# A change to a kernel

A Trainium2 kernel in raw Bass. Each change is traced through the code before it is run; then its result is given, and at the end why.

## The inputs

From the reference program:

~~~python
D_MODEL = 1024
BATCH = 1
SEQ = 512
DEPTH = 1
D_MIX = D_MODEL
ATTN_HEAD_DIM = 64
ATTN_HEADS = (D_MIX // 2) // ATTN_HEAD_DIM
ATTN_KV_HEADS = 2
ATTN_WIDTH = ATTN_HEADS * ATTN_HEAD_DIM
ATTN_KV_WIDTH = ATTN_KV_HEADS * ATTN_HEAD_DIM
WINDOW = 128
BLOCK = 128
ROPE_THETA = 10000.0
GLA_HEADS = 4
GLA_WIDTH = D_MIX - ATTN_WIDTH
GLA_DV = GLA_WIDTH // GLA_HEADS
GLA_DK = GLA_DV // 2
GLA_QK_WIDTH = GLA_HEADS * GLA_DK
GLA_GATE_RANK = 16
GLA_GATE_TAU = 16.0
GLA_CHUNK = 64
D_FF = 2816
PLE_DIM = 256
EPS = 1e-6
IN_SIZES = (ATTN_WIDTH, ATTN_KV_WIDTH, ATTN_KV_WIDTH,
            GLA_QK_WIDTH, GLA_QK_WIDTH, GLA_WIDTH, GLA_GATE_RANK, GLA_WIDTH)
D_IN = sum(IN_SIZES)
DEPTH_2 = 2
CHUNK = 64
Q_BLOCK = 128
ROPE_THETA_2 = 500000.0
ROPE_FRACTION = 4
NORM_EPS = 1e-6
N_MIXERS = 2
DIFF_HEAD_DIM = 64
DIFF_HEADS = D_MODEL // (2 * DIFF_HEAD_DIM)
DIFF_V_DIM = 2 * DIFF_HEAD_DIM
DSA_HEAD_DIM = 64
DSA_HEADS = D_MODEL // DSA_HEAD_DIM
DSA_Q_RANK = D_MODEL // 4
def setup_inputs(seed=0):
    out = dict(first_inputs(seed))
    for name, value in second_inputs(seed + 1).items():
        if name != "x":
            out[name + "_2"] = value
    return out
def setup_inputs(seed=0):
    import zlib
    import numpy as np
    out = dict(_drawn_inputs(seed))
    spreads = {}
    factors = {'q_norm': 7.131,
     'k_norm': 6.378,
     'attn_sinks': 7.237,
     'gla_b_gate': 2.745,
     'ple_gate_norm': 4.716,
     'norm_mix_2': 2.681,
     'norm_mlp_2': 2.733,
     'diff_q_norm_2': 5.074,
     'diff_k_norm_2': 5.011,
     'diff_lam_k1_2': 6.801,
     'diff_subln_2': 4.07,
     'dsa_cq_norm_2': 7.723,
     'dsa_q_norm_2': 8.0,
     'dsa_k_norm_2': 8.0}
    for name, (base, spread) in spreads.items():
        noise = np.random.default_rng([zlib.crc32(name.encode()), seed]).standard_normal(out[name].shape)
        drawn = base * np.exp(spread * noise) if base else spread * noise
        out[name] = __import__('jax').numpy.asarray(drawn.astype(out[name].dtype))
    for name, factor in factors.items():
        out[name] = (out[name] * factor).astype(out[name].dtype)
    return out
~~~

## The kernel

This version passes the check below. Parts that the changes do not touch are left out, as marked.

~~~python
from contextlib import ExitStack
import math
import numpy as np
import concourse.bass as bass
from concourse import mybir
F32 = mybir.dt.float32
F32R = mybir.dt.float32r
BF16 = mybir.dt.bfloat16
I32 = mybir.dt.int32
U8 = mybir.dt.uint8
ALU = mybir.AluOpType
ACT = mybir.ActivationFunctionType
AX = mybir.AxisListType
P = 128
D = 1024
S = 512
KT = D // P
NT = S // P
BC = 256
EPS = 1e-6
BIG = 1e30
# ... lines 22 to 77 left out
    at, n = {}, 0
# ... lines 79 to 96 left out
def program(nc, io, out):
    at = plan()
    NB = at["end"]
    ctx = ExitStack()
    with ctx:
# ... lines 102 to 104 left out
        def sem(name):
            if name not in sems:
                sems[name] = ctx.enter_context(nc.semaphore(name))
            return sems[name]
        x_res = sb("x_res", [P, KT, S])
        w_raw = sb("w_raw", [P, 2, KT * BC])
        w_hi = sb("w_hi", [P, 2, KT * BC], F32R)
        w_lo = sb("w_lo", [P, 2, KT * BC], F32R)
# ... lines 113 to 115 left out
        KB = KT * S * 4
# ... lines 117 to 124 left out
        xg2_hi, xg2_lo, h2_hi, h2_lo, free_x2, free_h2 = h_hi, h_lo, xg_hi, xg_lo, free_h, free_x
        level = alias("level", [P, 8, P], U8, 2 * KB + 14 * S * 4)
        wgu = alias("wgu", [16, 256], F32, 2 * KB + 15 * S * 4)
        rstd = alias("rstd", [P, S], F32, 4 * KB)
# ... lines 129 to 131 left out
        buf_c = sb("buf_c", [P, 2, S])
# ... lines 133 to 146 left out
        kmask = nc.alloc_sbuf_tensor_at("kmask", [P, NT - 1, 2 * S], BF16, offset=arena_at + 8192 * 4)
# ... lines 148 to 174 left out
        PACK = {"dq": 0, "dk": 2, "qi": 4, "kx": 5, "sq": 6, "sk": 8}
# ... lines 176 to 181 left out
        def wait_lo(e, c, j=0):
            e.wait_ge(sem("lo_done"), 2 * j + (c + 1))
        def load(e, c, j, src, nk=KT, cols=BC):
            if c >= 2 or not isinstance(j, int):
                e.wait_ge(sem("lo_done"), 2 * j + (c - 1))
            dst = w_raw[:, c % 2, :].rearrange("p (k f) -> p k f", f=BC)[:, 0:nk, 0:cols]
            e.dma_start(dst, src).then_inc(sem(f"landed{c % 2}"), 16)
        def used(c):
            if c == at["dsa"] + 3:
                return 2 * 2 * BC
            return KT * BC
        def hi(e, c, j=0):
            if c >= NB:
                return
            e.wait_ge(sem(f"landed{c % 2}"), 16 * j + 16 * (c // 2 + 1))
            if c >= 2:
                e.wait_ge(sem("pe_blk"), 2 * j + (c - 1))
            n = used(c)
            e.activation(w_hi[:, c % 2, 0:n], w_raw[:, c % 2, 0:n], ACT.Copy).then_inc(sem("hi_done"), 1)
        def lo(e, c, j=0):
            if c >= NB:
                return
            e.wait_ge(sem("hi_done"), 2 * j + (c + 1))
            n = used(c)
            e.tensor_tensor(w_lo[:, c % 2, 0:n], w_raw[:, c % 2, 0:n], w_hi[:, c % 2, 0:n].bitcast(F32),
                            ALU.subtract).then_inc(sem("lo_done"), 1)
# ... lines 208 to 225 left out
        k2 = arena[:, 0:4096].rearrange("p (k t) -> p k t", t=S)
        v2 = arena[:, 4096:8192].rearrange("p (n f) -> p n f", n=NT)
        q2 = free_h2[:, 0:KT, :]
        qi = arena[:, 8192:10240].rearrange("p (k t) -> p k t", t=S)
        ki = arena[:, 10240:10752]
        cq_hi, cq_lo = h2_lo[:, 0:2, :], h2_lo[:, 2:4, :]
        cq = free_h2[:, 0:2, :]
        kw = free_h2[:, 2, :]
        index_score = [None, free_h2[:, 13, :], free_h2[:, 12, :], rstd[:]]
        p0 = [b[:, :, :] for b in (buf_c, buf_d)]
        pt0 = [b[:, :, :] for b in (buf_a, buf_b)]
        sq_sq = v2.rearrange("p n f -> p (n f)").rearrange("p (k t) -> p k t", t=S)
        def bank0(h):
            return psum[:, 6 - 2 * h:8 - 2 * h, :]
        def heads8(v):
            return v.rearrange("p c (g k) -> p (c g) k", k=P)
        emb_sum, emb_rms, pos_row = sig[:, 0, :], sig[:, 1, :], sig[0:1, 2, :]
# ... lines 243 to 251 left out
        ql = [free_h[:, 15, :], buf_c[:, 0, :], buf_c[:, 1, :], free_x[:, 12, :], free_x[:, 15, :], cos_t[:, :],
# ... lines 253 to 264 left out
        first_mask, band_mask, chunk_mask = mask_bf[:, 0:512], mask_bf[:, 256:512], mask_bf[:, 512:640]
        widx = sm[:, 32:64].rearrange("p (n h) -> p n h", n=NT)
        no_sinks = sm[:, 88:96]
        top8 = sm[:, 80:88]
        GN = {
# ... lines 270 to 273 left out
            "dk": dict(tiles=[(k2[:, t, :], k2[:, t, :], t, gains[:, G_DK:G_DK + 1]) for t in range(KT)], sel=0,
                       pairs=[k2[:, 2 * i:2 * i + 2, :] for i in range(4)]),
            "kx": dict(tiles=[(kw, ki, 0, None)], pairs=[kw.unsqueeze(1)], sel=0),
            "sk": dict(tiles=[(k2[:, t, :], k2[:, t, :], t, gains[:, G_SK:G_SK + 1]) for t in range(KT)], sel=0,
                       pairs=[k2[:, 2 * i:2 * i + 2, :] for i in range(4)]),
# ... lines 279 to 286 left out
        def squares(name, i):
            if name == "sq":
                return GN[name]["pairs"][i]
            return (buf_a, buf_b, buf_c, sq)[i] if name == "sub" else sq
# ... lines 291 to 303 left out
        def _(sp):
# ... lines 305 to 309 left out
            def row(r, src):
# ... lines 311 to 391 left out
            def load_proj():
                c = at["proj"]
                sp.wait_ge(sem("lo_done"), c - 1)
                sp.dma_start(w_raw[:, c % 2, :].rearrange("p (k f) -> p k f", k=2),
                             rows(io["ple_w_proj"][0], 0, 2)).then_inc(sem(f"landed{c % 2}"), 16)
            ffn("ffn2", GROUPS1, io["ffn2_w_gate"][0], io["ffn2_w_up"][0], io["ffn2_w_down"][0], between=load_proj)
            plain("gate", io["ple_w_gate"][0], 4)
            def gather(r, name, z, i):
                if name == "sq":
                    sp.wait_ge(*((sem("up_copied"), 7) if i == 0 else (sem("evac"), at["dsa"] + 8)))
# ... lines 402 to 433 left out
            def load2(c, w, cols):
                sp.wait_ge(sem("lo_done"), c - 1)
                sp.dma_start(w_raw[:, c % 2, 0:2 * cols].rearrange("p (k f) -> p k f", k=2),
                             rows(w, 0, 2)).then_inc(sem(f"landed{c % 2}"), 16)
# ... lines 438 to 443 left out
            sp.wait_ge(sem("evac"), c + 4)
# ... lines 445 to 480 left out
        def _(pe):
# ... lines 482 to 487 left out
            def begin(c, j=0):
                wait_lo(pe, c, j)
                if c >= 2 or not isinstance(j, int):
                    pe.wait_ge(sem("evac"), 2 * j + (c - 1))
# ... lines 492 to 505 left out
            def tok_part(c, m, width, per_bank, after=None, a=(xg_hi, xg_lo), mid=None):
                for t in range(NT):
                    dst = two(c, m + t // per_bank)[:, (t % per_bank) * width:(t % per_bank + 1) * width]
                    ts = slice(t * P, (t + 1) * P)
# ... lines 510 to 621 left out
            pe.wait_ge(sem("evac"), c + 4)
# ... lines 623 to 677 left out
            pe.wait_ge(sem("evac"), c + 10)
# ... lines 679 to 837 left out
            def pairs_attention(name, dsa, early=False):
# ... lines 839 to 841 left out
                def scores(u):
# ... lines 843 to 846 left out
                    if dsa:
                        if g == 0:
                            pe.wait_ge(sem("kmask_done"), n)
                        if u < 2:
                            pe.wait_ge(sem("evac"), c + 11 + u)
# ... lines 852 to 904 left out
                if dsa:
# ... lines 906 to 913 left out
            pe.wait_ge(sem("evac"), c + 12)
# ... lines 915 to 924 left out
            c = at["dsa"]
            def dots(n, heads):
                for hh in heads:
                    u = 8 * (n - 1) + hh
                    if u == 0:
                        pe.wait_ge(*turned_back(PACK["qi"]))
                        pe.wait_ge(*turned_back(PACK["kx"]))
                        pe.wait_ge(sem("kswap"), 48)
                    if u >= 2:
                        pe.wait_ge(sem("dot_relu"), u - 1)
                    hs = slice(HD * (hh % 2), HD * (hh % 2) + HD)
                    mm(bank[6 + u % 2][:, 0:(n + 1) * P], qi[hs, hh // 2, n * P:(n + 1) * P],
                       ki[hs, 0:(n + 1) * P]).then_inc(sem("dots"), 1)
            def up(c, n_tiles, width, after=None):
                begin(c)
                pe.wait_ge(*use("cq", "_out", 2))
                for t in range(n_tiles):
                    if t >= 2:
                        pe.wait_ge(sem("up_copied"), (0 if n_tiles == 4 else 3) + t - 1)
                    for k in range(2):
                        wt = slice(k * width + t * P, k * width + (t + 1) * P)
                        last = mm3(pair_bank(c, t), (w_hi[:, c % 2, wt], w_lo[:, c % 2, wt]),
# ... lines 947 to 950 left out
            def widx_rows():
                pe.wait_ge(sem("evac"), c + 3)
# ... lines 953 to 955 left out
            def in_k1(k):
# ... lines 957 to 962 left out
                if k == 5:
                    gn_stat("sk", 0)
                if k == 6:
                    rope_turn(PACK["kx"])
            def in_k2(k):
                if k == 2:
# ... lines 969 to 984 stand in the diff
                if h == 0:
                    pe.wait_ge(*use("sk", "_nrm", 8))
                else:
                    pe.wait_ge(sem("rs_q"), 1)
                    pe.wait_ge(sem("rope_sin"), PACK["sk"] + 2)
                for cc in range(2):
                    mm(bank0(h)[:, cc, :].rearrange("p (g k) -> p g k", k=P), ident_bf[:],
                       chunk_mask.unsqueeze(1).to_broadcast([P, 4, P]), True, False)
                for g in range(4):
                    for cc in range(2):
                        hs = slice(HD * cc, HD * cc + HD)
                        last = mm(bank0(h)[:, cc, g * P:(g + 1) * P], q2[hs, 4 * h + g, 0:P], k2[hs, 4 * h + g, 0:P],
                                  False, g == 3)
                last.then_inc(sem("n0_s"), 1)
            def first_transposes(h):
                pe.wait_ge(sem("n0_prob"), h + 1)
                for g in range(4):
                    for cc in range(2):
                        part = slice(g * P, (g + 1) * P)
                        last = pe.transpose(bank0(h)[:, cc, part], p0[h][:, cc, part], ident[:])
                last.then_inc(sem("n0_t"), 1)
            def first_values(h):
                pe.wait_ge(sem("n0_ptc"), h + 1)
                pe.wait_ge(sem("evac"), c + 10 + 2 * h)
                for g in range(4):
                    for cc in range(2):
                        head, part = 2 * (4 * h + g) + cc, slice(g * P, (g + 1) * P)
                        last = mm(bank[6 + h][HD * cc:HD * cc + HD, part], v2[:, 0, head * HD:(head + 1) * HD],
                                  pt0[h][:, cc, part])
                last.then_inc(sem("n0_pv"), 1)
            def in_v(b, i):
                j = 8 * b + i
                if j in (0, 2, 4, 6):
                    gn_step("sk", j)
                    gn_step("sk", j + 1)
# ... lines 1020 to 1023 left out
                if j in (7, 9):
                    rope_turn(PACK["sk"] + (j - 7) // 2)
# ... lines 1026 to 1049 left out
            pe.wait_ge(sem("evac"), c + 12)
# ... lines 1051 to 1053 left out
            pe.wait_ge(sem("evac"), NB)
# ... lines 1055 to 1063 left out
        def _(act):
# ... lines 1065 to 1078 left out
            def ffn(name, groups, p, gated, p_next, between=None, before_down=None):
                stats(p)
                for g, tiles in enumerate(groups):
                    c, h0, s0 = at[name, g, "up"], hcount[0], scount[0]
                    hcount[0] += tiles // 2
                    def gated_pair(j, first=False):
                        if first:
                            hi(act, c + 2, j)
                        act.wait_ge(sem("evac"), 2 * j + (c + 1))
                        a(buf_c[:], buf_a[:], ACT.Silu).then_inc(sem("silu"), 1)
# ... lines 1089 to 1111 left out
                    for i in range(4):
                        if g == len(groups) - 1 and p_next is not None:
                            act.wait_ge(sem("evac"), c + i + 1)
# ... lines 1115 to 1170 left out
            for i in range(10):
                hi(act, c + 2 + i)
                if i < 3:
                    act.wait_ge(sem("evac"), c + i + 1)
                    gn_square("gq", i)
                if i == 4:
# ... lines 1177 to 1179 left out
                    a(buf_c[:], buf_c[:], ACT.Exp, scale=-1.0).then_inc(sem("gate_exp"), 1)
                    act.wait_ge(sem("gate_exp"), 1)
                    a(buf_c[:], buf_c[:], ACT.Ln, bias=one[:]).then_inc(sem("gate_ln"), 1)
# ... lines 1183 to 1224 left out
            act.wait_ge(sem("evac"), at["mix"] + 10)
# ... lines 1226 to 1234 left out
            def wout(name, p):
                c = at[name]
                for i in range(4):
                    act.wait_ge(sem("evac"), c + i + 1)
# ... lines 1239 to 1245 left out
            def embed(g):
                if g == 0:
                    c = at["proj"]
                    act.wait_ge(sem("ssq_done"), 21)
                    for t in range(KT):
# ... lines 1251 to 1257 left out
                        done = sem("emb_copied") if t < KT - 1 else sem("evac")
# ... lines 1259 to 1264 left out
            ffn("ffn2", GROUPS1, 2, True, 3, between=embed, before_down=p_split)
            stats(3)
            c = at["gate"]
            for i in range(4):
                act.wait_ge(sem("evac"), c + i + 1)
                a(sig[:, 2 * i:2 * i + 2, :], buf_a[:], ACT.Sigmoid).then_inc(sem("sig"), 1)
                hi(act, c + 2 + i)
# ... lines 1272 to 1276 left out
            for i in range(12):
                hi(act, c + 2 + i)
                if i < 8:
                    act.wait_ge(sem("evac"), c + i + 1)
# ... lines 1281 to 1283 left out
            def pairs_attention(name, dsa):
                units = MASK_UNITS if dsa else PAIR_UNITS
                def exp(u):
# ... lines 1287 to 1290 left out
                    for cc in range(2):
                        g, n = units[u]
                        last = a(free_x2[:, 2 * (u % 3) + cc, 0:w], bank[2 * ((u + dsa) % 2) + cc][:, 0:w], ACT.Exp,
                                 scale=rs_q[:, n, 2 * g + cc:2 * g + cc + 1] if dsa else 1.0,
                                 bias=sm[:, so + cc:so + cc + 1], accum_out=sm[:, so + 2 + cc:so + 3 + cc])
                    last.then_inc(use(name, "_exp")[0], 1)
                def ptc(u):
# ... lines 1298 to 1301 left out
                    if dsa:
# ... lines 1303 to 1306 left out
                def out_tile(g):
                    act.wait_ge(*use(name, "_pv", 4 * (g + 1)))
                    if dsa:
# ... lines 1310 to 1319 left out
                for u, (g, n) in enumerate(units):
                    ptc(u)
                    if u + 2 < len(units):
                        exp(u + 2)
                    if u % NT == 1 and u > NT:
# ... lines 1325 to 1331 stand in the diff
                out_tile(len(units) // NT - 1)
            pairs_attention("a2", False)
            gn_rms("sub")
            gn_split("sub", h2_hi)
            wout("wout2", 5)
            ffn("mlp0", GROUPS2, 5, False, 6)
            c = at["dsa"]
            stats(6)
            def relus(n, heads=range(8)):
                for hh in heads:
                    u, w = 8 * (n - 1) + hh, (n + 1) * P
                    act.wait_ge(sem("dots"), u + 1)
                    if u >= 2:
                        act.wait_ge(sem("dot_acc"), u - 1)
                    a(buf_c[:, u % 2, 0:w], bank[6 + u % 2][:, 0:w], ACT.Relu).then_inc(sem("dot_relu"), 1)
            def up_copies(b, n, dst, done=0, between=None):
                for t in range(n):
# ... lines 1349 to 1352 left out
                    a(dst[:, t, :], pair_bank(b, t), ACT.Copy).then_inc(sem("up_copied") if t < n - 1 else sem("evac"), 1)
                    if between:
                        between(t)
            def v_copies(b, f0):
# ... lines 1357 to 1360 left out
                last.then_inc(sem("evac"), 1)
            hi(act, c + 2)
            act.wait_ge(sem("evac"), c + 1)
            gn_square("cq", 0)
            gn_rms("cq")
            hi(act, c + 3)
            gn_split("cq", cq_hi)
            hi(act, c + 4)
            act.wait_ge(sem("evac"), c + 3)
            gn_square("kx", 0)
            up_copies(c + 3, 4, qi, between=lambda t: gn_rms("kx") if t == 2 else None)
            hi(act, c + 5)
            gn_square("sk", 0)
            hi(act, c + 6)
# ... lines 1375 to 1385 stand in the diff
                else:
                    act.wait_ge(sem("pe_blk"), c + 8)
                ins = a(sq_sq[:, t, :], pair_bank(c + 7, t), ACT.Square)
                if t % 2:
# ... lines 1390 to 1396 stand in the diff
                    act.wait_ge(sem("evac"), c + 7)
# ... lines 1398 to 1404 stand in the diff
                for cc in range(2):
                    for g in range(4):
                        i, part = 4 * cc + g, slice(g * P, (g + 1) * P)
                        head = 2 * (4 * h + g) + cc
                        last = a(p0[h][:, cc, part], bank0(h)[:, cc, part], ACT.Exp, scale=rs_q[:, 0, head:head + 1],
# ... lines 1410 to 1418 left out
            hi(act, c + 9)
            gn_rms("sq")
            v_copies(c + 8, 0)
            hi(act, c + 10)
            first_exp(0)
            v_copies(c + 9, BC)
            hi(act, c + 11)
# ... lines 1426 to 1430 left out
            hi(act, c + 12)
# ... lines 1432 to 1441 left out
        def _(dve):
            chain = [0]
            def link(ins):
                chain[0] += 1
                ins.then_inc(sem("dve_chain"), 1)
                dve.wait_ge(sem("dve_chain"), chain[0])
            def tt(o, x, y, op):
                return dve.tensor_tensor(o, x, y, op)
            def stt(o, x, s_, y, op0, op1):
                return dve.scalar_tensor_tensor(out=o, in0=x, scalar=s_, in1=y, op0=op0, op1=op1)
            def ts(o, x, s1, s2, op0, op1=None):
                if op1 is None:
                    return dve.tensor_scalar(o, x, s1, None, op0)
                return dve.tensor_scalar(o, x, s1, s2, op0, op1)
            def fin(p, t):
                dve.wait_ge(sem("xg_hi_done"), 8 * p + t + 1)
                stt(xg(p)[1][:, t, :], x_res[:, t, :], ngain(p, t), xg(p)[0][:, t, :].bitcast(F32),
                    ALU.mult, ALU.subtract).then_inc(sem("xg_done"), 1)
            def stats(p):
                dve.wait_ge(sem("rms"), p + 1)
                link(dve.reciprocal(rstd[:], rstd[:]))
                if p in (1, 4, 6):
                    link(dve.reciprocal(rstd_tok[:], rstd_tok[:]))
            def evac_scaled(c, dst, j=0, ms=(0, 1)):
                dve.wait_ge(sem("pe_blk"), 2 * j + (c + 1))
                for m in ms:
                    last = tt(dst[:, m, :], two(c, m), rstd[:], ALU.mult)
                last.then_inc(sem("evac"), 1)
            def evac_tok(c, dst, f0):
# ... lines 1471 to 1474 left out
                last.then_inc(sem("evac"), 1)
            def residual(c, i, scale, p_next):
# ... lines 1477 to 1480 left out
                last.then_inc(sem("evac"), 1)
# ... lines 1482 to 1486 left out
            def ffn(name, groups, p, gated, scale, p_next, between=None, before_down=None):
                hid_hi, hid_lo = hidden(p)
                stats(p)
                for g, tiles in enumerate(groups):
                    c, h0, s0 = at[name, g, "up"], hcount[0], scount[0]
                    hcount[0] += tiles // 2
                    def gated_pair(j, first=False):
# ... lines 1494 to 1496 left out
                        dve.wait_ge(sem("evac"), 2 * j + (c + 2))
                        dve.wait_ge(sem("silu"), j + (s0 + 1))
                        tt(buf_d[:], buf_b[:], buf_c[:], ALU.mult).then_inc(sem("hmul"), 1)
                        dve.wait_ge(sem("h_hi_done"), j + (h0 + 1))
                        tt(hid_lo[:, bass.ds(2 * j, 2), :], buf_d[:], hid_hi[:, bass.ds(2 * j, 2), :].bitcast(F32),
                           ALU.subtract).then_inc(sem("h_done"), 1)
                        lo(dve, c + 3, j)
                    def square_pair(j, first=False):
                        if first:
                            lo(dve, c + 2, j)
                        for s_ in range(2):
                            evac_scaled(c + s_, buf_b, j)
                            dve.wait_ge(sem("evac"), 2 * j + (c + s_ + 1))
                            stt(buf_d[:], buf_b[:], 0.0, buf_b[:], ALU.max, ALU.mult).then_inc(sem("hmul"), 1)
                            dve.wait_ge(sem("h_hi_done"), 2 * j + (h0 + s_ + 1))
                            ht = bass.ds(4 * j + 2 * s_, 2)
                            tt(hid_lo[:, ht, :], buf_d[:], hid_hi[:, ht, :].bitcast(F32),
                               ALU.subtract).then_inc(sem("h_done"), 1)
# ... lines 1515 to 1532 left out
            def gn_rsqrt(name):
                dve.wait_ge(*use(name, "_rms", 1))
                link(dve.reciprocal(rs_sq[:], rs_sq[:]))
                for n in range(NT):
                    last = dve.tensor_copy(rs_wide[0:16, n * P:(n + 1) * P], rs_sq[32 * n:32 * n + 16, :])
                link(last)
                link(dve.tensor_copy(rs_hi[:], rs_wide))
                tt(rs_lo[:], rs_wide, rs_hi[:].bitcast(F32), ALU.subtract).then_inc(use(name, "_rs")[0], 1)
# ... lines 1541 to 1549 left out
            def gq_out(i, o):
                dve.wait_ge(*use("gq", "_rot", i + 1))
                tt(buf_b[:, i % 2, :], bank[4 + i % 2], sin_t[:], ALU.mult).then_inc(use("gq", "_sin")[0], 1)
                dve.wait_ge(*use("gq", "_sin", i + 1))
                dve.wait_ge(*use("gq", "_cos", i + 1))
                tt(o, buf_b[:, i % 2, :], buf_c[:, i % 2, :], ALU.add).then_inc(use("gq", "_out")[0], 1)
# ... lines 1556 to 1563 left out
            def rope(r):
# ... lines 1565 to 1567 left out
                tt(buf_b[:, r % 2, :], bank[5], sin_t[:], ALU.mult).then_inc(sem("rope_sin"), 1)
                dve.wait_ge(sem("rope_sin"), r + 1)
                dve.wait_ge(sem("rope_cos"), r + 1)
                tt(buf_b[:, r % 2, :], buf_b[:, r % 2, :], buf_a[:, r % 2, :], ALU.add).then_inc(sem("rope_sum"), 1)
            def gn_split(name, dhi, dlo, rsqrt=True):
# ... lines 1573 to 1576 left out
                for i, (z, o, idx, g) in enumerate(tiles):
# ... lines 1578 to 1582 left out
                    tt(dlo[:, o, :], scaled(name, i), dhi[:, o, :].bitcast(F32), ALU.subtract).then_inc(use(name, "_out")[0], 1)
# ... lines 1584 to 1587 left out
            def angles(k):
# ... lines 1589 to 1594 left out
                for _ in range(3):
                    part = few_bits(left)
# ... lines 1597 to 1601 left out
                ts(cos_t[:], cos_t[:], -1.0, math.pi / 2, ALU.mult, ALU.add).then_inc(sem("angles"), 1)
            def setup(g):
# ... lines 1604 to 1615 left out
                ts(sm[0:8, 66:74], ident[0:8, 0:8], gains[0:8, G_SINK:G_SINK + 1], None, ALU.mult).then_inc(sem("lam_prod"), 1)
# ... lines 1617 to 1648 left out
            last.then_inc(sem("evac"), 1)
            lo(dve, c + 4)
            dve.wait_ge(sem("pe_blk"), c + 4)
            tt(glr, two(c + 3, 0)[0:16, :], rstd[0:16, :], ALU.mult).then_inc(sem("evac"), 1)
# ... lines 1653 to 1663 left out
            stt(buf_c[:], buf_a[:], -1.0, buf_a[:], ALU.mult, ALU.max).then_inc(sem("gate_abs"), 1)
# ... lines 1665 to 1678 left out
            def gla_args(l):
# ... lines 1680 to 1682 left out
                tt(odd(ql[l], l), b[:, :, 1, :], ref, ALU.subtract).then_inc(sem("gla_d"), 1)
            def gla_keys(l):
                dve.wait_ge(sem("gla_e"), (2, 4, 5, 8, 9, 10, 11)[FORMED.index(l)])
                ke = blocks(flat(kl[l]), l)[:, :, 0, :]
                tt(ke, ke, blocks(flat(gk), l)[:, :, 0, :], ALU.mult).then_inc(sem("gla_k"), 1)
# ... lines 1688 to 1704 left out
            tt(gkx.rearrange("p m (t s) -> p (m t) s", s=P), c4.rearrange("p m t s -> p (m t) s")[:, :, P - 1:P].to_broadcast([P, 2 * NT, P]),
               c4.rearrange("p m t s -> p (m t) s"), ALU.subtract).then_inc(sem("gla_d"), 1)
# ... lines 1707 to 1716 left out
            tt(gkx, gkx, gk, ALU.mult).then_inc(sem("gla_kx"), 1)
            def a1_max(h):
# ... lines 1719 to 1726 left out
                tt(sm[:, so + 12:so + 16].rearrange("p (a b) -> p a b", b=2), low, sink, ALU.subtract).then_inc(sem("a1_m"), 1)
            def a1_norm(h):
# ... lines 1729 to 1733 left out
                tt(pv, pv, sm[:, so + 8:so + 12].unsqueeze(2).to_broadcast([P, 4, 2 * P]), ALU.mult).then_inc(sem("a1_prob"), 1)
            def a1_lo(t):
                dve.wait_ge(sem("a1_hi"), t + 1)
                tt(h_lo[:, t, :], bank[6 + t % 2], h_hi[:, t, :].bitcast(F32), ALU.subtract).then_inc(sem("a1_out"), 1)
# ... lines 1738 to 1785 left out
            for h in range(4):
# ... lines 1787 to 1789 left out
                stt(gla_o[:, h, :], bank[4 + h], gains[:, G_GLA:G_GLA + 1], gog[:, h, :], ALU.mult, ALU.mult).then_inc(sem("gla_oc"), 1)
# ... lines 1791 to 1795 left out
            def p_split():
                dve.wait_ge(sem("p_hi"), 1)
                dve.tensor_tensor(p_lo[:], psum[:, 6:8, :], p_hi[:].bitcast(F32), ALU.subtract).then_inc(sem("p_lo"), 1)
# ... lines 1799 to 1813 left out
            for i in range(4):
# ... lines 1815 to 1818 left out
                for t in (2 * i, 2 * i + 1):
                    tt(x_res[:, t, :], x_res[:, t, :], emb[:, t, :], ALU.add).then_inc(sem("ple_x"), 1)
# ... lines 1821 to 1838 left out
            gn_rsqrt("dk")
            for i in range(4):
                evac_tok(c + 8 + i, v2, i * BC)
                lo(dve, c + 10 + i)
# ... lines 1843 to 1846 left out
            def pairs_attention(name, dsa, between=None, early=False):
                units = MASK_UNITS if dsa else PAIR_UNITS
                def smax(u):
                    g, n = units[u]
                    w, so, b = (n + 1) * P, 8 * (u % 4), 2 * ((u + dsa) % 2)
                    dve.wait_ge(*use(name, "_s", u + 1))
                    ins = dve.tensor_reduce(sm[:, so:so + 2], psum[:, b:b + 2, 0:w], AX.X, ALU.max, negate=True)
                    if dsa:
                        link(ins)
                        ins = tt(sm[:, so:so + 2], sm[:, so:so + 2], rs_q[:, n, 2 * g:2 * g + 2], ALU.mult)
                    ins.then_inc(use(name, "_m")[0], 1)
                def norm(u):
                    w, so = (units[u][1] + 1) * P, 8 * (u % 4)
                    dve.wait_ge(*use(name, "_exp", u + 1))
                    link(dve.reciprocal(sm[:, so + 4:so + 6], sm[:, so + 2:so + 4]))
                    p0, p1 = (free_x2[:, 2 * (u % 3) + cc, 0:w] for cc in range(2))
                    if dsa:
                        ts(p0, p0, sm[:, so + 4:so + 5], None, ALU.mult)
                        ts(p1, p1, sm[:, so + 5:so + 6], None, ALU.mult).then_inc(use(name, "_prob")[0], 1)
                    else:
                        d = free_x2[:, 6 + u % 2, 0:w]
                        ts(p0, p0, sm[:, so + 4:so + 5], None, ALU.mult)
                        link(tt(sm[:, so + 5:so + 6], sm[:, so + 5:so + 6], gcol[:, 4:5], ALU.mult))
                        if u >= 2:
                            dve.wait_ge(*use(name, "_t", u - 1))
                        stt(d, p1, sm[:, so + 5:so + 6], p0, ALU.mult, ALU.add).then_inc(use(name, "_prob")[0], 1)
                def out_tile(g):
                    dve.wait_ge(*use(name, "_hi", g + 1))
                    n, g0 = 1 + g // 2, 4 * (g % 2)
                    part = slice(n * P, (n + 1) * P)
                    tt(h2_lo[:, g0:g0 + 4, part], bank[6 + g % 2].rearrange("p (a q) -> p a q", q=P),
                       h2_hi[:, g0:g0 + 4, part].bitcast(F32), ALU.subtract).then_inc(use(name, "_oc")[0], 1)
# ... lines 1879 to 1881 left out
                if not dsa:
                    smax(0)
                smax(1)
                for u, (g, n) in enumerate(units):
# ... lines 1886 to 1888 left out
                    if dsa and u % NT == 1 and u > NT:
                        out_tile(u // NT - 1)
                    if between:
                        between(u)
                if dsa:
                    out_tile(len(units) // NT - 1)
            pairs_attention("a2", False)
            gn_split("sub", h2_hi, h2_lo)
            for i in range(4):
                residual(at["wout2"], i, 1.0, 5)
            ffn("mlp0", GROUPS2, 5, False, 1.0, 6)
            c = at["dsa"]
            rs_clear()
            stats(6)
            def index_sum(n, between=None):
                w = (n + 1) * P
                sc = index_score[n][:, 0:w]
                for hh in range(8):
                    u = 8 * (n - 1) + hh
                    dve.wait_ge(sem("dot_relu"), u + 1)
                    if hh == 0:
                        ts(sc, buf_c[:, u % 2, 0:w], widx[:, n, 0:1], None, ALU.mult).then_inc(sem("dot_acc"), 1)
                    else:
                        dve.wait_ge(sem("dot_acc"), u)
                        stt(sc, buf_c[:, u % 2, 0:w], widx[:, n, hh:hh + 1], sc, ALU.mult, ALU.add).then_inc(sem("dot_acc"), 1)
                    if between:
                        between(hh)
                dve.wait_ge(sem("dot_acc"), 8 * n)
                link(tt(sc[:, n * P:], sc[:, n * P:], chunk_mask, ALU.add))
            took = {1: 0, 2: 0, 3: 0}
            def take(n, rounds):
                sc = index_score[n][:, 0:(n + 1) * P]
                for j in range(took[n], min(took[n] + rounds, TOPK // 8)):
                    took[n] = j + 1
                    turn = (n - 1) * (TOPK // 8) + j + 1
                    dve.max(top8, sc).then_inc(sem("top8"), 1)
                    dve.wait_ge(sem("top8"), turn)
                    dve.match_replace(sc, top8, sc, -3e38).then_inc(sem("taken"), 1)
                    dve.wait_ge(sem("taken"), turn)
            def mask(n):
                ts(kmask[:, n - 1, 0:(n + 1) * P], index_score[n][:, 0:(n + 1) * P], -2e38, -BIG, ALU.is_gt,
                   ALU.mult).then_inc(sem("kmask_done"), 1)
            evac_scaled(c, cq)
            lo(dve, c + 2)
            evac_scaled(c + 1, k2[:, 0:2, :])
            gn_rsqrt("cq")
            lo(dve, c + 3)
            gn_split("cq", cq_hi, cq_lo, rsqrt=False)
            evac_scaled(c + 2, kw.unsqueeze(1), ms=(0,))
            lo(dve, c + 4)
            gn_rsqrt("kx")
            lo(dve, c + 5)
            gn_scale("kx", 0)
            dve.wait_ge(sem("widx_t"), 1)
            dve.tensor_scalar(widx, bank[7].rearrange("p (n f) -> p n f", f=P)[:, :, HD:HD + 8],
                              (8 ** -0.5) * (HD ** -0.5), None, ALU.mult).then_inc(sem("widx_read"), 1)
            rope(PACK["qi"])
            rope(PACK["kx"])
# ... lines 1947 to 1971 stand in the diff
            gn_scale("sk", 3)
            rope(PACK["sq"] + 1)
            gn_scale("sk", 4)
            gn_scale("sk", 5)
            take(2, 1)
            gn_scale("sk", 6)
            gn_scale("sk", 7)
            take(2, 1)
            rope(PACK["sk"])
            take(2, 1)
# ... lines 1982 to 1989 stand in the diff
                    dve.wait_ge(sem("rs_q"), 1)
                m = sm0[:, 3 * h, :]
                link(dve.tensor_reduce(m, heads8(bank0(h)), AX.X, ALU.max, negate=True))
                rs = rs_q[:, 0, 8 * h:8 * h + 8].rearrange("p (g c) -> p c g", c=2)
                m = m.rearrange("p (c g) -> p c g", c=2)
                tt(m, m, rs, ALU.mult).then_inc(sem("n0_m"), 1)
            def first_norm(h):
                dve.wait_ge(sem("n0_exp"), h + 1)
                r = sm0[:, 3 * h + 2, :]
                link(dve.reciprocal(r, sm0[:, 3 * h + 1, :]))
                tt(heads8(p0[h]), heads8(p0[h]), r.unsqueeze(2).to_broadcast([P, 8, P]), ALU.mult).then_inc(sem("n0_prob"), 1)
            def first_lo(h):
                dve.wait_ge(sem("n0_hi"), h + 1)
                tt(h2_lo[:, 4 * h:4 * h + 4, 0:P], bank[6 + h].rearrange("p (a q) -> p a q", q=P),
                   h2_hi[:, 4 * h:4 * h + 4, 0:P].bitcast(F32), ALU.subtract).then_inc(sem("n0_oc"), 1)
            first_max(0)
# ... lines 2006 to 2033 stand in the diff
            for u in range(0, 2 * NT, 2):
                dve.wait_ge(sem("y_tr"), u + 1)
                if u:
                    dve.wait_ge(sem("y_copied"), u)
# ... lines 2038 to 2040 left out
        def _(pool):
            def add_squares(ready, done, r0, d0, dst):
                for t in range(1, KT):
                    pool.wait_ge(sem(ready), r0 + t + 1)
                    if t == 1:
                        ins = pool.tensor_tensor(dst, sq[:, 0, :], sq[:, 1, :], ALU.add)
                    else:
                        pool.wait_ge(sem(done), d0 + t - 1)
                        ins = pool.tensor_tensor(dst, dst, sq[:, t % 2, :], ALU.add)
# ... lines 2050 to 2052 left out
            def gq_cos():
                for i in range(5):
# ... lines 2055 to 2057 left out
                    pool.tensor_tensor(buf_c[:, i % 2, :], buf_a[:, i % 2, :], cos_t[:], ALU.mult).then_inc(use("gq", "_cos")[0], 1)
# ... lines 2059 to 2084 left out
            fin(4)
            pool.wait_ge(sem("tables"), 2)
            for r in range(4):
                pack_cos(r)
            fin(5)
# ... lines 2090 to 2095 stand in the diff
          "ffn2_w_down", "ple_gate_norm", "ple_w_gate", "ple_w_proj", "ple_norm", "positions_2", "norm_mix_2",
          "norm_mlp_2", "mlp_w1_2", "mlp_w2_2", "diff_w_in_2", "diff_q_norm_2", "diff_k_norm_2", "diff_lam_q1_2",
          "diff_lam_k1_2", "diff_lam_q2_2", "diff_lam_k2_2", "diff_subln_2", "diff_w_out_2", "dsa_w_in_2",
          "dsa_cq_norm_2", "dsa_w_uq_2", "dsa_w_uq_idx_2", "dsa_q_norm_2", "dsa_k_norm_2", "dsa_w_out_2"]
def kernel(**inputs):
# ... lines 2101 to 2112 left out
~~~

## The check

Each version is built for the chip and then run in the instruction-level simulator with its race detector on. The run must end, and the outputs must be finite and agree with the reference within bounds. A version can fail by a data race, a semaphore race, a deadlock, NaN or inf, wrong values, a read of memory that it has not written, or a refusal by the build. The simulator fills memory that was never written with NaN and refuses most reads of bytes that still belong to an earlier tile. The race detector takes semaphore waits and drains, with what follows from them, as order. Queue order serves between TensorE's matmuls and transposes, except in the row-tile case below; on another engine it does not order a compute instruction's write after an earlier compute instruction's read, whatever the distance. It also counts as data races, when nothing orders them, two engines on one PSUM bank and 32-partition quadrant, reads included; two matmuls from different row tiles of one tiling mode into one bank and quadrant; and two Pool instructions in which different Q7 cores both read or both write the same 16 partitions, the cores being counted from each operand's start partition. A wait on an engine's compute instruction covers its earlier compute instructions. Most reads of SBUF or PSUM bytes last written under another tensor's name are refused, padding included.

## Change 1, to the kernel above

~~~diff
--- before.py
+++ after.py
@@ -969,16 +969,19 @@
                     pe.wait_ge(sem("widx_read"), 1)
                 if 2 <= k < 6:
                     dots(1, (2 * k - 4, 2 * k - 3))
-                if k == 6:
+                if k == 4:
                     gn_stat("sk", 1)
+                if k >= 6:
+                    dots(2, (2 * k - 12, 2 * k - 11))
             def in_k3(k):
-                if 1 <= k < 5:
-                    dots(2, (2 * k - 2, 2 * k - 1))
+                if k < 2:
+                    dots(2, (2 * k + 4, 2 * k + 5))
+                elif k < 6:
+                    dots(3, (2 * k - 4, 2 * k - 3))
                 if k == 6:
                     gn_stat("sk", 2)
             def in_uq(t):
-                dots(3, (t,))
-                if t == 3:
+                if t == 2:
                     gn_stat("sk", 3)
             def first_scores(h):
                 pe.wait_ge(*turned_back(PACK["sk"] + h))
@@ -1325,7 +1328,7 @@
                         out_tile(u // NT - 1)
                     if dsa and u == 0:
                         first_out(1)
-                    if dsa and u == 3:
+                    if dsa and u == 6:
                         hi(act, at["dsa"] + 13)
                 if not dsa:
                     sqrt_table()
@@ -1375,11 +1378,11 @@
             act.wait_ge(sem("evac"), c + 5)
             gn_square("sk", 1)
             relus(1)
-            hi(act, c + 7)
-            relus(2, (0, 1))
+            relus(2)
             act.wait_ge(sem("evac"), c + 6)
             gn_square("sk", 2)
-            relus(2, range(2, 8))
+            hi(act, c + 7)
+            relus(3)
             def uq_tile(t):
                 if t < KT - 1:
                     act.wait_ge(sem("up_mm"), 3 + t + 1)
@@ -1390,7 +1393,6 @@
                     ins.then_inc(sem("q_sq"), 1)
                 ins = a(q2[:, t, :], pair_bank(c + 7, t), ACT.Copy, scale=gcol[:, 2:3])
                 ins.then_inc(sem("up_copied") if t < KT - 1 else sem("evac"), 1)
-                relus(3, (t,))
             for t in range(KT):
                 uq_tile(t)
                 if t == 1:
@@ -1398,7 +1400,7 @@
                     gn_square("sk", 3)
                 if t == 3:
                     hi(act, c + 8)
-                if t == 5:
+                if t == 4:
                     gn_rms("sk")
             def first_exp(h):
                 act.wait_ge(sem("n0_m"), h + 1)
@@ -1947,25 +1949,30 @@
             evac_scaled(c + 4, k2[:, 2:4, :])
             lo(dve, c + 6)
             index_sum(1)
+            def in_sum2(hh):
+                if hh == 1:
+                    take(1, 1)
+                if hh == 3:
+                    take(1, 1)
+                    evac_scaled(c + 5, k2[:, 4:6, :])
+            index_sum(2, between=in_sum2)
+            def in_sum3(hh):
+                if hh in (0, 1, 5):
+                    take(1, 1)
+                if hh == 3:
+                    lo(dve, c + 7)
+            dve.wait_ge(sem("evac"), c + 6)
+            index_sum(3, between=in_sum3)
             take(1, 2)
-            evac_scaled(c + 5, k2[:, 4:6, :])
-            lo(dve, c + 7)
-            index_sum(2, between=lambda hh: take(1, 1) if hh in (3, 5) else None)
-            take(1, 3)
             evac_scaled(c + 6, k2[:, 6:8, :])
-            dve.wait_ge(sem("evac"), c + 7)
-            def in_sum3(hh):
-                if hh in (1, 2, 3, 5, 6):
-                    take(1, 1)
-                if hh == 4:
-                    lo(dve, c + 8)
-                if hh == 6:
-                    gn_rsqrt("sk")
-            index_sum(3, between=in_sum3)
+            take(1, 4)
+            lo(dve, c + 8)
+            take(1, 2)
+            gn_rsqrt("sk")
+            take(1, 16)
+            mask(1)
             gn_scale("sk", 0)
             gn_scale("sk", 1)
-            take(1, 16)
-            mask(1)
             lo(dve, c + 9)
             rope(PACK["sq"])
             gn_scale("sk", 2)
@@ -1982,8 +1989,7 @@
             rope(PACK["sk"] + 1)
             dve.wait_ge(sem("rs_t"), 1)
             dve.reciprocal(rs_q[:], bank[4][:, P:2 * P].rearrange("p (n r) -> p n r", r=32)[:, :, 0:16]).then_inc(sem("rs_q"), 1)
-            lo(dve, c + 10)
-            take(2, 1)
+            take(2, 2)
             def first_max(h):
                 dve.wait_ge(sem("n0_s"), h + 1)
                 if h == 0:
@@ -2006,28 +2012,25 @@
             take(2, 2)
             first_norm(0)
             first_max(1)
-            take(2, 2)
-            lo(dve, c + 11)
-            take(2, 1)
+            take(2, 4)
             first_norm(1)
             first_lo(0)
             take(2, 16)
             mask(2)
-            lo(dve, c + 12)
+            take(3, 3)
             pairs_attention("a3", True, early=True)
-            take(3, 2)
+            take(3, 4)
             def top(u):
-                if u == 0:
+                if u == 1:
                     dve.wait_ge(sem("kmask_done"), 2)
                     first_lo(1)
-                if u == 3:
-                    lo(dve, c + 13)
-                elif u <= 13:
-                    take(3, 2 if u == 13 else 1)
+                if u >= 3:
+                    take(3, 1)
                 if u == 13:
                     take(3, 16)
                     mask(3)
             pairs_attention("a3", True, between=top)
+            dve.wait_ge(sem(f"landed{(c + 15) % 2}"), 16 * ((c + 15) // 2 + 1))
             for i in range(4):
                 residual(at["wout3"], i, 1.0, 7)
             ffn("mlp1", GROUPS2, 7, False, 1.0, None)
@@ -2090,6 +2093,17 @@
             fin(6)
             for r in range(4, 10):
                 pack_cos(r)
+            def lo_parts(c):
+                pool.wait_ge(sem("hi_done"), c + 1)
+                pool.wait_ge(sem("lo_done"), c)
+                pool.wait_ge(sem(f"landed{(c + 1) % 2}"), 16 * ((c + 1) // 2 + 1))
+                for q in range(4):
+                    part = slice(q * S, (q + 1) * S)
+                    last = pool.tensor_tensor(w_lo[:, c % 2, part], w_raw[:, c % 2, part], w_hi[:, c % 2, part].bitcast(F32),
+                                              ALU.subtract)
+                last.then_inc(sem("lo_done"), 1)
+            for b in range(10, 14):
+                lo_parts(at["dsa"] + b)
             fin(7)
 INPUTS = ["x", "p", "ffn1_norm", "ffn1_w_gate", "ffn1_w_up", "ffn1_w_down", "mix_norm", "w_in", "q_norm", "k_norm",
           "attn_sinks", "gla_w_gate_up", "gla_b_gate", "gla_out_norm", "w_out", "ffn2_norm", "ffn2_w_gate", "ffn2_w_up",
~~~

### Trace

1. Hunks in order.
 - PE `in_k2`/`in_k3`/`in_uq`: `dots(2)` and `dots(3)` move earlier (banks 6, 7; semaphores `dots`, `dot_relu`), and `gn_stat("sk", 1)` and `gn_stat("sk", 3)` move earlier.
 - ACT attention: `hi(act, at["dsa"] + 13)` moves from u == 3 to u == 6.
 - ACT: `relus(2)` becomes whole, `hi(c + 7)` goes after `gn_square("sk", 2)`, and `relus(3)` goes ahead of the uq tiles. `gn_rms("sk")` moves to t == 4.
 - DVE: `index_sum(2)` and `index_sum(3)` move ahead; `evac_scaled(c + 5)` goes inside sum 2 and `evac_scaled(c + 6)` after sum 3. The wait on `evac` falls from c + 7 to c + 6. `take`, `mask(1)`, `lo` and `gn_rsqrt` shift.
 - DVE: `lo` of blocks 10 to 13 is removed, `take` is respaced, and a `landed` wait for block c + 15 is added before `wout3`.
 - Pool: `lo_parts` for blocks 10 to 13 increments `lo_done`.

2. Dots coverage. Block 5 (`in_k2`): k = 2..5 gives `dots(1)` heads 0..7; k = 6 gives heads 0, 1 of n = 2 (u = 8, 9); k = 7 gives heads 2, 3 (u = 10, 11). Block 6 (`in_k3`): k = 0 gives heads 4, 5 and k = 1 heads 6, 7 (u = 12..15); k = 2..5 gives n = 3 heads 0..7 (u = 16..23). Each head occurs once and u is in order, so `dots` counts to 24 as the relus expect.

3. Do dots, relus and sums form a cycle? Dot u waits `dot_relu` >= u - 1, relu u waits `dots` >= u + 1 and `dot_acc` >= u - 1, and sum u waits `dot_relu` >= u + 1. At sum 2, hh == 3 (u = 11), `evac_scaled(c + 5)` waits `pe_blk` >= c + 6. Block 5 needs dots up to u = 11, whose wait is `dot_relu` >= 11, relu u = 10, which needs `dot_acc` >= 9. All of that precedes the evacuation. Block 6 begins on `evac` >= c + 5, given by `evac_scaled(c + 4)`, and on `lo(dve, c + 6)`, which is before `index_sum(1)`. No cycle.

4. ACT side. After `relus(2)` (relu u = 15 needs dots u = 15, at block 6, k = 1) it waits `evac` >= c + 6, which DVE gives at hh == 3 of sum 2. Then `gn_square("sk", 2)` serves `gn_stat("sk", 2)` at k == 6. `hi(act, c + 7)` needs `pe_blk` >= c + 6, already met, and precedes `relus(3)`, so `lo(dve, c + 7)` at hh == 3 of sum 3 finds `hi_done`. This order runs.

5. Stats. `gn_stat("sk", 1)` at k == 4 needs the square that ACT makes before `relus(1)`. `gn_stat("sk", 3)` at t == 2 needs the square after `uq_tile(1)`, which waits `evac` >= c + 7 from `evac_scaled(c + 6)`. `gn_rms("sk")` at t == 4 follows. DVE reaches `lo(dve, c + 8)` before `gn_rsqrt("sk")`, and ACT's `hi(act, c + 8)` at t == 3 comes before `gn_rms`. The orders match.

6. The moved sum: which memory does it write? `index_score = [None, free_h2[:, 13, :], free_h2[:, 12, :], rstd[:]]`. For n = 3, `sc = index_score[3][:, 0:512]`, the whole of `rstd` ([P, 512]). Head 0 overwrites it: `ts(sc, buf_c[:, u % 2, 0:w], widx[:, n, 0:1], None, ALU.mult)`; the other seven add to it. Who still needs `rstd`? `evac_scaled` does: `tt(dst[:, m, :], two(c, m), rstd[:], ALU.mult)`.

7. Old order: `evac_scaled(c + 6, k2[:, 6:8, :])`, then `dve.wait_ge(sem("evac"), c + 7)`, then `index_sum(3)`; the wait closed the last read of `rstd`. New order: wait `evac` >= c + 6, `index_sum(3, between=in_sum3)`, `take(1, 2)`, then `evac_scaled(c + 6, k2[:, 6:8, :])`. The wait covers only block 5's read. Does any line between restore `rstd`? `take(1, ...)` touches `free_h2[:, 13, :]` and `top8`; `lo` touches `w_lo`. `stats(6)` ran earlier. Nothing printed restores it, so key tiles 6 and 7 are multiplied by index scores instead of the reciprocal rms.

8. Is it a race? All these accesses are on DVE, the sum's end is `link(...)`, and `evac` >= c + 6 orders the earlier read before the overwrite. The order is defined, so the damage is in the numbers.

9. Could per-token normalisation absorb the wrong factor? A score varies by partition (query token) as well as by column, while the right factor is a per-token one. So the directions of the key vectors in tiles 6 and 7 change. It does not cancel.

10. How large are the numbers? The sum ends with `tt(sc[:, n * P:], sc[:, n * P:], chunk_mask, ALU.add)`, on columns 384..511. The mask's fill is in a left-out line, but `BIG = 1e30` is the program's masking constant and `mask` writes `-BIG`. The same `chunk_mask` is added to the attention scores in `first_scores`, where it has to mask. With -1e30 there, `evac_scaled` gives entries near 1e30 times a projection. `gn_square("sk", 3)` squares them to about 1e60, over fp32's 3.4e38, so inf appears. The stat is taken on PE, where inf against a selector's zero is NaN. If the fill were small, the result would be finite and wrong.

11. Pool's `lo_parts(c)`: four parts of S = 512 cover KT*BC = 2048. Waiting `lo_done` >= c puts its increment after block c - 1's. `hi_done` >= c + 1 carries `pe_blk` >= c - 1, so PE has finished with that `w_lo` slot. Operands are SBUF on 128 partitions, legal for Pool.

12. Return to DVE: could `lo` of block c + 14 increment before Pool's block c + 13? The new wait needs block c + 15 landed; its load waits `lo_done` >= c + 14, which is Pool's last increment. That handover is ordered. Whether SP holds a load behind something else is in left-out lines.

13. `top8` turns: `take(1, 16)`, then `take(2, 16)`, then `take(3)` keep `turn` rising, so `top8` and `taken` match.

14. Weighing. The overwrite of `rstd` is certain on every schedule and no ordering fault was found ahead of it. The forecast is that block 6's evacuation multiplies by masked scores and overflow appears in the square; the alternative is finite wrong values if the mask's fill is small.

Verdict before the run: it produces NaN or inf (chance of passing: 3 in 100).

### Result

The version produced NaN or inf.

~~~text
NonfiniteError: dt.float32@arena_set+3072:[[10752, 128], [1, 1024]]_acted has 8192 nonfinite elements, 6.25%
~~~

## Trying a fix

Step 7 found it, with step 10's overflow: `arena_set+3072`, 1024 columns wide, is `k2[:, 6:8, :]`. The 8192 nonfinite elements fit two tiles of 64 by 64 masked scores. The repair tried here saves `rstd`; evacuating before sum 3 would deadlock on block 6's `dots(3)`.

~~~diff
--- before.py
+++ after.py
@@ -1465,8 +1465,8 @@
                 if p in (1, 4, 6):
                     link(dve.reciprocal(rstd_tok[:], rstd_tok[:]))
-            def evac_scaled(c, dst, j=0, ms=(0, 1)):
+            def evac_scaled(c, dst, j=0, ms=(0, 1), by=rstd[:]):
                 dve.wait_ge(sem("pe_blk"), 2 * j + (c + 1))
                 for m in ms:
-                    last = tt(dst[:, m, :], two(c, m), rstd[:], ALU.mult)
+                    last = tt(dst[:, m, :], two(c, m), by, ALU.mult)
                 last.then_inc(sem("evac"), 1)
             def evac_tok(c, dst, f0):
@@ -1963,7 +1963,8 @@
                     lo(dve, c + 7)
             dve.wait_ge(sem("evac"), c + 6)
+            link(dve.tensor_copy(sq_sq[:, 7, :], rstd[:]))
             index_sum(3, between=in_sum3)
             take(1, 2)
-            evac_scaled(c + 6, k2[:, 6:8, :])
+            evac_scaled(c + 6, k2[:, 6:8, :], by=sq_sq[:, 7, :])
             take(1, 4)
             lo(dve, c + 8)
~~~

The linked copy preserves the reciprocal rms before head 0 overwrites `rstd`, and block 6 then multiplies by that copy. ACT reaches `uq_tile(7)`, which overwrites `sq_sq[:, 7, :]`, only after waiting for `evac` >= c + 7, so the copy's last read is ordered. The second attention's values are finished by then. The risks are an unprinted user of that part of `v2` and a fault in the new Pool handover that the overflow hid; both look smaller than the chance of a pass. Chance of passing: 80 in 100.

The patched version passed the check.

The pass confirms that the saved reciprocal rms cures the fault with the moved sums, the earlier dots and the Pool hunk kept; the patched version was not run on a chip. It costs one linked copy on the Vector engine and holds tile 7 of `sq_sq` until block 6 is evacuated. That nothing else uses that tile meanwhile rested partly on left-out lines. No hunk was tested alone.

## Why change 1 failed

The deciding rule comes from the code: a value must not be overwritten before its last read. Before the change, `evac_scaled(c + 6, ...)` and the wait on `evac` of `c + 7` preceded `index_sum(3)`, so the last read of `rstd` came first. The order on the Vector engine is fixed, so a chip would also scale by the wrong values.

The trace in hindsight. Steps 6 and 7 decided it and step 10 carried it to the overflow. Step 3 is false where it says "whose wait is `dot_relu` >= 11, relu u = 10, which needs `dot_acc` >= 9". Dot u = 11 waits for `u - 1`, which is 10; relu u = 9 supplies that and needs `dot_acc` >= 8. The conclusion of no cycle stands.

Step 10 guessed the mask's fill from `BIG`; the nonfinite count supports a large fill and settles the doubt left in step 14. Steps 2 to 5 rest partly on left-out lines for where the `in_*` hooks are called. Step 12's open question about loads held on SP is settled for the simulator by the patched version, which leaves the `lo_parts` handover alone and runs to the end. The trace named no second fault, and the run showed none.

To carry over. When work is moved ahead of another step, look up the physical buffer behind each name it writes, and check that every read of the old contents still comes first, or that a copy is kept for the later reads. A removed or lowered wait, such as `c + 7` becoming `c + 6`, can point to a read that no longer comes first.
